# A change to a kernel

A Trainium2 kernel in raw Bass. Each change is traced through the code before it is run; then its result is given, and at the end why.

## The inputs

From the reference program:

~~~python
D_MODEL = 1024
BATCH = 1
SEQ = 512
DEPTH = 1
DEC_BATCH = 8
DEC_SEQ = 8
PAST_LEN = 2048
PAGE_SIZE = 128
MIX_W = D_MODEL
ATT_W = MIX_W // 2
SGU_W = MIX_W - ATT_W
N_ATT_HEADS = 8
D_V = ATT_W // N_ATT_HEADS
D_QK = D_V // 2
N_SGU_GROUPS = 8
SGU_GC = SGU_W // N_SGU_GROUPS
CHUNK = 128
IN_W = 3 * ATT_W + 2 * SGU_W
N_EXPERT_GROUPS = 4
EXPERTS_PER_GROUP = 4
N_EXPERTS = N_EXPERT_GROUPS * EXPERTS_PER_GROUP
TOP_K_IN_GROUP = 2
D_EXPERT = D_MODEL // 2
Q_BLOCK = 128
KV_PAGES_PER_STEP = 8
EPS = 1e-6
kernel_name = "hymba_diffattn_sgu_hmoe_step"
F32 = jnp.float32
_drawn_inputs = setup_inputs
def setup_inputs(seed: int = 0) -> dict:
    key = jax.random.key(seed)
    ks = iter(jax.random.split(key, 48))
    def nrm(shape, scale):
        return jax.random.normal(next(ks), shape, F32) * scale
    n_pages = PAST_LEN // PAGE_SIZE
    n_pool = (5 * DEC_BATCH * n_pages) // 4
    page_table = jax.random.permutation(next(ks), n_pool)[:DEC_BATCH * n_pages].reshape(DEC_BATCH, n_pages).astype(jnp.int32)
    L = DEPTH
    return {
        "x_prompt": nrm((BATCH, SEQ, D_MODEL), 1.0),
        "x_sample": nrm((DEC_BATCH, DEC_SEQ, D_MODEL), 1.0),
        "cache_k": nrm((L, n_pool, PAGE_SIZE, N_ATT_HEADS, 2 * D_QK), 1.0),
        "cache_v": nrm((L, n_pool, PAGE_SIZE, N_ATT_HEADS, D_V), 1.0),
        "page_table": page_table,
        "c_prompt": nrm((BATCH, D_MODEL), 1.0),
        "c_sample": nrm((DEC_BATCH, D_MODEL), 1.0),
        "w_ada": nrm((L, D_MODEL, 6 * D_MODEL), 0.5 * D_MODEL ** -0.5),
        "b_ada": nrm((L, 6 * D_MODEL), 0.02),
        "g_pre_mix": 1.0 + nrm((L, D_MODEL), 0.05),
        "g_post_mix": 1.0 + nrm((L, D_MODEL), 0.05),
        "g_pre_ffn": 1.0 + nrm((L, D_MODEL), 0.05),
        "g_post_ffn": 1.0 + nrm((L, D_MODEL), 0.05),
        "w_in": nrm((L, D_MODEL, IN_W), D_MODEL ** -0.5),
        "lam_q1": nrm((L, D_QK), 0.1),
        "lam_k1": nrm((L, D_QK), 0.1),
        "lam_q2": nrm((L, D_QK), 0.1),
        "lam_k2": nrm((L, D_QK), 0.1),
        "g_subln": 1.0 + nrm((L, D_V), 0.05),
        "sgu_ln_g": 1.0 + nrm((L, SGU_W), 0.05),
        "sgu_ln_b": nrm((L, SGU_W), 0.02),
        "sgu_ws": nrm((L, N_SGU_GROUPS, CHUNK, CHUNK), CHUNK ** -0.5),
        "sgu_bs": 1.0 + nrm((L, N_SGU_GROUPS, CHUNK), 0.02),
        "w_out": nrm((L, MIX_W, D_MODEL), MIX_W ** -0.5),
        "w_rg": nrm((L, D_MODEL, N_EXPERT_GROUPS), D_MODEL ** -0.5),
        "b_rg": nrm((L, N_EXPERT_GROUPS), 0.01),
        "w_re": nrm((L, D_MODEL, N_EXPERTS), D_MODEL ** -0.5),
        "b_re": nrm((L, N_EXPERTS), 0.01),
        "w_gate": nrm((L, N_EXPERTS, D_MODEL, D_EXPERT), D_MODEL ** -0.5),
        "w_up": nrm((L, N_EXPERTS, D_MODEL, D_EXPERT), D_MODEL ** -0.5),
        "w_down": nrm((L, N_EXPERTS, D_EXPERT, D_MODEL), D_EXPERT ** -0.5),
    }
def setup_inputs(seed=0):
    import zlib
    import numpy as np
    out = dict(_drawn_inputs(seed))
    spreads = {}
    factors = {'g_post_ffn': 4.085,
     'lam_q1': 3.72,
     'lam_k1': 4.334,
     'lam_q2': 3.919,
     'lam_k2': 3.804,
     'sgu_bs': 4.377,
     'b_re': 7.126}
    for name, (base, spread) in spreads.items():
        noise = np.random.default_rng([zlib.crc32(name.encode()), seed]).standard_normal(out[name].shape)
        drawn = base * np.exp(spread * noise) if base else spread * noise
        out[name] = __import__('jax').numpy.asarray(drawn.astype(out[name].dtype))
    for name, factor in factors.items():
        out[name] = (out[name] * factor).astype(out[name].dtype)
    return out
~~~

## The kernel

This version passes the check below. Parts that the changes do not touch are left out, as marked.

~~~python
import math
from contextlib import ExitStack
import numpy as np
import concourse.bass as bass
from concourse import mybir
ALU = mybir.AluOpType
ACT = mybir.ActivationFunctionType
F32 = mybir.dt.float32
I32 = mybir.dt.int32
AX = mybir.AxisListType.X
P = 128
D = 1024
KC = D // P
SEQ = 512
SB, ST, NS = 8, 8, 64
TOK = SEQ + NS
NT = 5
# ... lines 18 to 26 left out
BIG = 1e37
UNIT = 4096
MAIN = NE
FIXED = 2
WIDE = 7
HALF = P // 2
# ... lines 33 to 38 stand in the diff
    return e < FIXED or e % 2 == 0
def rows(t):
    return P if t < 4 else NS
def constant_table():
# ... lines 43 to 62 left out
    row = (p // 16) * ST + t
# ... lines 64 to 74 left out
    at, parts = {}, []
# ... lines 76 to 78 left out
        at[name] = (n, a.shape[1])
# ... lines 80 to 86 left out
class Layout:
    RING, X, HT, MP = 0, 6 * UNIT, 6 * UNIT + 5120, 6 * UNIT + 9728
    QKT, V, MIX, CST = MP + 4096, MP + 8704, MP + 11264, MP + 16384
    def __init__(self, sb, ps, where, ncst):
        self.sb, self.ps, self.where = sb, ps, where
# ... lines 92 to 97 left out
        self.mix = self.at(self.MIX, NT * D).rearrange("p (t n) -> p t n", t=NT)
        self.n_small = 0
    def at(self, off, n, p0=0, p1=P):
        return self.sb[p0:p1, off:off + n]
    def cst(self, name, p1=P):
        off, n = self.where[name]
        return self.at(self.CST + off, n, 0, p1)
    def take(self, n):
        off = self.small + self.n_small
        self.n_small += n
        return off
def chain(eng, sem, start=0):
    count = [start]
    def link(ins):
        count[0] += 1
        ins.then_inc(sem, 1)
        eng.wait_ge(sem, count[0])
    link.count = count
# ... lines 116 to 127 left out
ADA_SEQS = 9
# ... lines 129 to 132 left out
class Program:
    def __init__(self, nc, a, o, where, ncst, ctx):
# ... lines 135 to 137 left out
        self.PS = ctx.enter_context(nc.psum_tensor("ps", [P, 8, 512], F32))
        self.L = Layout(sb, self.PS, where, ncst)
        L = self.L
        self.ints = ctx.enter_context(nc.sbuf_tensor("ints", [P, 96], I32))
# ... lines 142 to 152 left out
        self.mod = nc.dram_tensor("mod_rows", (NS + 1, 6 * D), F32).ap()
        self.h2 = nc.dram_tensor("h2_rows", (TOK, D), F32).ap()
# ... lines 155 to 168 left out
        self.weights = self.lam[:, 100:110].rearrange("p (t j) -> p t j", t=NT)
        self.x1 = L.at(L.X, NT * D).rearrange("p (t n) -> p t n", t=NT)
    def sem(self, name):
        self.passing.append(self.nc.alloc_semaphore(name=name))
        return self.passing[-1]
    def stand_apart(self, eng):
        eng.sem_inc(self.apart, 1)
    def lasting(self, name):
        return self.ctx.enter_context(self.nc.semaphore(name))
# ... lines 178 to 181 left out
    def condition(self, block):
        nc, a, L, PS = self.nc, self.a, self.L, self.PS
# ... lines 184 to 188 left out
        ssq_done, rstd_done, xn_done, tr_done, ev_a, ev_d = (self.sem(n) for n in
                                                             ("ssq_done", "rstd_done", "xn_done", "tr_done",
                                                              "evac_act", "evac_dve"))
        dchain, pchain = self.sem("dve_chain_a"), self.sem("pool_chain_a")
# ... lines 193 to 205 left out
        c0 = L.X + 2048 + 256
# ... lines 207 to 341 left out
        PS, L = self.PS, self.L
# ... lines 343 to 345 left out
        PS, L = self.PS, self.L
# ... lines 347 to 353 left out
        PS, L = self.PS, self.L
# ... lines 355 to 360 left out
        PS, L = self.PS, self.L
# ... lines 362 to 377 left out
        bank, n = 7, ADA_SEQS if r else 32
# ... lines 379 to 406 left out
        nc, a, o, L, PS = self.nc, self.a, self.o, self.L, self.PS
        grp_done, evac_done, post_done, post_ev = (self.sem(n) for n in ("grp_done", "evac_done", "post_done",
                                                                         "post_evac"))
        bn_done, rs_done, vs_ready, u_done, k_out, v_out, vs_out, ln_in = (
            self.sem(n) for n in ("bn_done", "rs_done", "vs_ready", "u_done", "k_out", "v_out", "vs_out", "ln_in"))
        dchain, pchain = self.sem("dve_chain_b"), self.sem("pool_chain_b")
        lam_in, lam_sum, lam_exp = (self.sem(n) for n in ("lam_in", "lam_sum", "lam_exp"))
        self.grp_done, self.evac_done, self.post_ev, self.posts = grp_done, evac_done, post_ev, 3 * NT
        summed = self.sem("summed")
        half = L.mix[0:NS, 3, 0:512]
# ... lines 417 to 461 left out
                pool.tensor_tensor(self.stats[0:n, 11:12], self.stats[0:n, 10:11], L.cst("half", n)[:, 0:1],
                                   ALU.pow).then_inc(rs_done, 1)
# ... lines 464 to 651 left out
        pool.tensor_tensor(ss[0:r], ss[0:r], self.L.cst("half", r)[:, 0:n], ALU.pow).then_inc(done, 1)
    def attend_prompt(self, block):
        nc, a, L, PS = self.nc, self.a, self.L, self.PS
# ... lines 655 to 657 left out
        dchain, pchain, zeroed = self.sem("dve_chain_c"), self.sem("pool_chain_c"), self.sem("c_zeroed")
        n0 = L.X
        pb = [[L.at(n0 + 4096 + 1024 * i + 512 * j, 512) for j in range(2)] for i in range(3)]
        at = [L.at(n0 + 7168 + 512 * i, 512).rearrange("p (b q) -> p b q", b=4) for i in range(2)]
# ... lines 662 to 797 left out
    def attend_sample(self):
        nc, a, L, PS = self.nc, self.a, self.L, self.PS
# ... lines 800 to 804 left out
        dchain, own_st, rs_done, o_own = (self.sem("d_" + n) for n in ("setup", "own_st", "reciprocal", "o_own"))
        n0 = L.X
        past = L.at(n0, PAST)
        S = [L.at(n0 + 2048 + 2112 * i, 2112) for i in range(2)]
        kt = [L.at(n0 + 6272 + 2048 * i, 2048).rearrange("p (h n) -> p h n", h=HP) for i in range(2)]
        at = L.at(n0 + 10368, 17 * NS).rearrange("p (g n) -> p g n", g=17)
# ... lines 811 to 814 left out
        base = L.at(n0 + 12224, NS)
# ... lines 816 to 819 left out
        with nc.Block() as block:
# ... lines 821 to 864 left out
            def _(act):
# ... lines 866 to 874 left out
                def step(b, par, keys, vals):
# ... lines 876 to 893 left out
                    if keys:
                        act.wait_ge(m_ready, b + 1)
                        act.activation(S[par], S[par], ACT.Exp, bias=nm[:, par:par + 1],
                                       accum_out=sums[:, par:par + 1]).then_inc(exp_done, 1)
                looped(act, step)
            @block.vector
            def _(dve):
# ... lines 901 to 918 left out
                def bias_max(b, ch, par):
# ... lines 920 to 922 left out
                    dve.tensor_tensor_reduce(out=S[par][:, 512 * ch:512 * ch + n],
# ... lines 924 to 926 left out
                                             accum_out=mx[:, ch:ch + 1]).then_inc(s_read, 1)
# ... lines 928 to 982 left out
            def _(pe):
# ... lines 984 to 996 left out
                def scores(b, ch, par):
                    bank = PS[:, 4 + (par + ch) % 2, :]
# ... lines 999 to 1008 left out
                def weights(f, part, par):
# ... lines 1010 to 1025 left out
                def values(f):
# ... lines 1027 to 1031 left out
                    for half in range(2):
                        pe.wait_ge(self.pages_full[V_SLOT[half]], 16 + 16 * f)
# ... lines 1034 to 1075 left out
    def merge(self, block):
        nc, a, L, PS = self.nc, self.a, self.L, self.PS
# ... lines 1078 to 1086 left out
        self.table_done, self.order_done = table_done, self.sem("e_order")
        h2_ev2 = self.sem("e_h2_ev_dve")
        h2_out2 = self.h2_outs = [h2_out, self.sem("e_h2_out1")]
        dchain, pchain = self.sem("dve_chain_e"), self.sem("pool_chain_e")
        mod = [L.at(L.MP + D * i, D) for i in range(6)]
        g_post, g_pre = L.at(L.QKT + 2048, D), L.at(L.QKT + 3072, D)
        sq = L.at(L.QKT + 4096, 512, 0, NS)
        hv = [L.at(L.V + D * i, D) for i in range(2)]
        osb = L.at(L.V + 2048, 512, 0, NS)
        mixT = [L.at(L.HT + D * i, D).rearrange("p (k t) -> p k t", k=KC) for i in range(2)]
        h2T = [L.at(L.HT + 2048 + D * i, D).rearrange("p (k t) -> p k t", k=KC) for i in range(2)]
        st = self.stats
        ss8, ss1, ss2 = st[:, 16:24], self.ssq, self.rstd
        x_of = [a["x_prompt"][0, t * P:(t + 1) * P, :] for t in range(4)] + \
# ... lines 1101 to 1107 stand in the diff
            room[k] += n
            assert room[k] <= 512
            return v
        t4 = lambda x: x.rearrange("p (t n) -> p t n", t=NT)
        eg, ee = t4(take("eg", 20)), t4(take("ee", 20))
        og, o1, o2 = (t4(take(n, 20)) for n in ("og", "o1", "o2"))
        gm, gs, rk = take("gm", 5), take("gs", 5), take("rk", 5)
        m12 = take("m12", 10).rearrange("p (t j) -> p t j", t=NT)
        ws = take("ws", 5)
        hot_all = take("hot", 256)
        hot = hot_all[:, 0:240].rearrange("p (j t e) -> p j t e", j=3, t=NT)
        both = hot_all[:, 160:256]
# ... lines 1120 to 1123 left out
        slotf = take("slotf", 10).rearrange("p (t j) -> p t j", t=NT)
        eid = take("eid", OVER + 1)
        G = L.at(L.MIX, 10 * (NTILE + 1)).rearrange("p (n c) -> p n c", n=10)
        C = L.at(L.MIX + 272, 10 * NTILE).rearrange("p (n c) -> p n c", n=10)
        row, below = L.at(L.MIX + 536, 10), L.at(L.MIX + 548, 10)
        R = L.at(L.MIX + 640, 10 * P).rearrange("p (n r) -> p n r", n=10)
# ... lines 1130 to 1142 stand in the diff
            for i in range(NT):
                sp.wait_ge(x_in[i], 16)
# ... lines 1145 to 1179 stand in the diff
            act.dma_start(g_post, a["g_post_mix"].partition_broadcast(P)).then_inc(mod_in, 16)
            act.dma_start(mod[0], row_of(2)).then_inc(mod_in, 16)
            act.dma_start(self.x1[:, 0, :], x_of[0]).then_inc(x_in[0], 16)
            act.dma_start(g_pre, a["g_pre_ffn"].partition_broadcast(P)).then_inc(mod_in, 16)
            act.dma_start(mod[1], row_of(4)).then_inc(mod_in, 16)
            act.dma_start(mod[2], row_of(3)).then_inc(mod_in, 16)
            for t in range(1, NT):
                act.dma_start(self.x1[0:rows(t), t, :], x_of[t]).then_inc(x_in[t], 16)
            for b in range(SB):
                act.dma_start(osb[ST * b:ST * b + ST].rearrange("t (h d) -> t h d", h=H),
# ... lines 1190 to 1243 stand in the diff
                dve.tensor_tensor(mod[i][0:n], mod[i][0:n], g_post[0:n], ALU.mult)
                link(dve.scalar_tensor_tensor(mod[i + 1][0:n], mod[i + 1][0:n], 1.0, g_pre[0:n], ALU.add, ALU.mult))
            dve.wait_ge(self.table_in, 64)
            link(dve.memset(self.logits, 0.0))
# ... lines 1248 to 1285 stand in the diff
            def bc(x, k):
                return x.unsqueeze(2).to_broadcast([P, NT, k])
            def first_max(dst, vals, top):
                link(dve.tensor_tensor(dst, vals, bc(top, 4), ALU.is_equal))
                link(dve.tensor_tensor(dst, dst, L.cst("desc").unsqueeze(1).to_broadcast([P, NT, 4]), ALU.mult))
                link(dve.tensor_reduce(rk, dst, AX, ALU.max))
# ... lines 1292 to 1328 stand in the diff
            link.count[0] += 1
            link(dve.tensor_scalar(narrow, narrow, float(HALF), None, ALU.mult))
            dve.scalar_tensor_tensor(place, key, 2.0 * P, place, ALU.mult, ALU.add).then_inc(dchain, 1)
            link.count[0] += 1
# ... lines 1333 to 1336 left out
                link(dve.tensor_tensor(over, over, delta, ALU.add))
            link(dve.tensor_tensor(oa, over.unsqueeze(1).to_broadcast([P, NE, NE]),
                                   L.cst("earlier").rearrange("p (e f) -> p e f", e=NE), ALU.mult))
            link(dve.tensor_reduce(ovpre, oa, AX, ALU.add))
# ... lines 1341 to 1347 stand in the diff
            link(dve.tensor_tensor(prod, rank, prod, ALU.add))
# ... lines 1349 to 1354 stand in the diff
            link(dve.tensor_reduce(below, G, AX, ALU.add))
            dve.tensor_tensor(C, G[:, :, 0:NTILE], G[:, :, 1:], ALU.subtract)
            link(dve.scalar_tensor_tensor(row, below, -float(P), sl, ALU.mult, ALU.add))
            link(dve.tensor_scalar(row, row, float(P), None, ALU.add))
            dve.tensor_tensor(R, row.unsqueeze(2).to_broadcast([P, 10, P]),
                              L.cst("row").unsqueeze(1).to_broadcast([P, 10, P]), ALU.is_equal).then_inc(picks_done, 1)
            C4 = C.rearrange("p (t j) c -> p t j c", j=2)
            dve.tensor_tensor(C4, C4, L.cst("token").unsqueeze(2).unsqueeze(3).to_broadcast([P, NT, 2, NTILE]),
                              ALU.mult).then_inc(dchain, 1)
            link.count[0] += 1
# ... lines 1365 to 1372 stand in the diff
            link(dve.tensor_reduce(key, oa, AX, ALU.add))
            dve.tensor_copy(self.ints[:, 80:80 + NE], key).then_inc(self.order_done, 1)
            link(dve.tensor_tensor(ovpre, ovpre, over, ALU.add))
            ob = ovall[:, 0:OVER * NE].rearrange("p (j e) -> p j e", j=OVER)
            link(dve.tensor_tensor(ob, ovpre.unsqueeze(1).to_broadcast([P, OVER, NE]),
                                   L.cst("index").unsqueeze(2).to_broadcast([P, OVER, NE]), ALU.is_le))
            link(dve.tensor_reduce(eid[:, 0:OVER], ob, AX, ALU.add))
            link(dve.tensor_scalar_min(eid[:, 0:OVER], eid[:, 0:OVER], float(NE - 1)))
            link(dve.tensor_copy(eid[:, OVER:OVER + 1], ovpre[:, NE - 1:NE]))
# ... lines 1382 to 1446 stand in the diff
            pe.matmul(PS[:, 7, RK:RK + 96], L.cst("before"), both, start=True, stop=False)
            for d in range(1, NT + 1):
# ... lines 1449 to 1460 stand in the diff
        out = {}
        for name, size in (("xg", D), ("xT", D), ("sg", DE), ("h", DE), ("hT", DE), ("y", D)):
# ... lines 1463 to 1472 stand in the diff
        B = self.expert_buffers()
        full0 = [16 * (STATIC_USES[s] + (s in W_OUT)) for s in range(6)]
        def tile_of(name, par, k, n):
            return B[name][par][:, 0:k * n].rearrange("p (k t) -> p k t", k=k)
        def bank(b, n):
            return PS[:, b, 0:4 * n].rearrange("p (k t) -> p k t", k=4)
# ... lines 1479 to 1487 left out
        def _(sp):
            def store(e, par, n):
                sp.wait_ge(y_a, e + 1)
                sp.wait_ge(y_d, e + 1)
# ... lines 1492 to 1509 left out
        def _(pool):
            def gather(e, par, n):
                if differs(e, 0) and differs(e, 1):
                    pool.wait_ge(x_tr, e - 1)
                index = self.ints[:, 60 + par:61 + par]
                pool.tensor_copy(index, self.ints[:, bass.ds(e, 1)]).then_inc(ix_done, 1)
                pool.wait_ge(ix_done, e + 1)
# ... lines 1517 to 1526 stand in the diff
            looped(pool, step)
        @block.scalar
        def _(act):
            def evac_x(e, par, n):
                act.wait_ge(x_tr, e + 1)
                act.activation(tile_of("xT", par, KC, n)[:, 0:4, :], bank(2, n), ACT.Copy).then_inc(xt_a, 1)
            evac_x(0, 0, P)
            def step(e, par, here, ahead, n, before, after):
                if here:
                    act.wait_ge(g_done, e + 1)
                    if differs(e, 0) and differs(e, 1):
                        act.wait_ge(h_done, e - 1)
                    act.activation(B["sg"][par][0:n], PS[P - n:P, 0, :], ACT.Silu).then_inc(sg_done, 1)
                if ahead:
                    evac_x(e + 1, 1 - par, after)
                if differs(e, 0):
                    act.wait_ge(d_done, e)
                    if differs(e, 1) and differs(e, 2):
                        act.wait_ge(y_out[1 - par], 8 * (e - 1 - (1 - par)))
                    act.activation(B["y"][1 - par][0:before, 0:512], PS[0:before, 5, :], ACT.Copy).then_inc(y_a, 1)
                if here:
                    act.wait_ge(h_tr, e + 1)
                    act.activation(tile_of("hT", par, FC, n), bank(4, n), ACT.Copy).then_inc(ht_ev, 1)
# ... lines 1550 to 1559 stand in the diff
                    dve.wait_ge(u_done, e + 1)
                    if differs(e, 0) and differs(e, 1):
# ... lines 1562 to 1568 stand in the diff
                        dve.wait_ge(y_out[1 - par], 8 * (e - 1 - (1 - par)))
                    dve.tensor_copy(B["y"][1 - par][0:before, 512:1024], PS[P - before:P, 6, :]).then_inc(y_d, 1)
            looped(dve, step)
        @block.tensor
        def _(pe):
            def tokens(e, par, n):
                pe.wait_ge(xg_in[par], 16 + 8 * (e - par))
                if differs(e, 0):
                    pe.wait_ge(xt_a, e)
                    pe.wait_ge(xt_d, e)
                if n < P:
                    self.stand_apart(pe)
                for k in range(KC):
# ... lines 1582 to 1587 stand in the diff
            def gate_up(e, par, n):
                pe.wait_ge(xt_a, e + 1)
                pe.wait_ge(xt_d, e + 1)
                if differs(e, 0):
                    pe.wait_ge(h_done, e)
                x = tile_of("xT", par, KC, n)
                w_gate = weights(EXPERT[par][0], e, par, KC)
                if n == P:
# ... lines 1596 to 1601 stand in the diff
                        last = pe.matmul(PS[n:P, 0, :], x[:, k, :], w_gate[:, k, :], start=k == 0, stop=k == KC - 1)
                        if k == KC - 1:
                            last.then_inc(g_done, 1)
                    last = pe.matmul(PS[0:n, 1, :], x[:, k, :], w_up[:, k, :], start=k == 0, stop=k == KC - 1)
                last.then_inc(u_done, 1)
            def down(e, par, n):
                pe.wait_ge(ht_ev, e + 1)
                if differs(e, 0):
                    pe.wait_ge(y_a, e)
                    pe.wait_ge(y_d, e)
# ... lines 1612 to 1623 left out
                last.then_inc(d_done, 1)
            def step(e, par, here, ahead, n, before, after):
# ... lines 1626 to 1631 left out
                if here:
                    pe.wait_ge(h_done, e + 1)
                    if differs(e, 0):
                        pe.wait_ge(ht_ev, e)
# ... lines 1636 to 1640 left out
                    last.then_inc(h_tr, 1)
            tokens(0, 0, P)
            looped(pe, step)
    def later_tiles(self, block):
        nc, L, PS = self.nc, self.L, self.PS
        (ix, xg_in, x_tr, xt, gate, silu, h_done, h_tr, ht, down, y_ready, y_out, up) = (
            self.sem("g_" + n) for n in ("index", "xg_in", "x_tr", "xt", "gate", "silu", "h", "h_tr", "ht", "down",
                                         "y_ready", "y_out", "up"))
        B = self.expert_buffers()
        k3 = lambda x, k: x.rearrange("p (k t) -> p k t", k=k)
        xg, xT, sg, h, hT, y = (B[n][0] for n in ("xg", "xT", "sg", "h", "hT", "y"))
# ... lines 1652 to 1671 left out
        def _(pool):
            def tile(j):
                index = self.ints[:, 60:61]
                pool.tensor_copy(index, self.ints[:, bass.ds(j + MAIN, 1)]).then_inc(ix, 1)
# ... lines 1676 to 1730 left out
    def combine(self, block):
        nc, a, o, L = self.nc, self.a, self.o, self.L
        y_in = [self.sem(f"h_y_in{t}") for t in range(NT)]
        sq, rs, out_done, stored = (self.sem("h_" + n) for n in ("sq", "rs", "out", "stored"))
        dchain, pchain, y_done = self.sem("dve_chain_h"), self.sem("pool_chain_h"), self.sem("h_y")
# ... lines 1736 to 1750 left out
        def _(act):
# ... lines 1752 to 1756 left out
            for t in range(NT):
# ... lines 1758 to 1761 left out
                act.activation(yb[t][1][0:n], yb[t][0][0:n], ACT.Square,
                               accum_out=self.rstd[0:n, t:t + 1]).then_inc(sq, 1)
# ... lines 1764 to 1796 left out
def build(nc, a, o):
    where, table, _ = constant_table()
# ... lines 1799 to 1816 left out
    _, table, past = constant_table()
# ... lines 1818 to 1825 left out
~~~

## The check

Each version is built for the chip and then run in the instruction-level simulator with its race detector on. The run must end, and the outputs must be finite and agree with the reference within bounds. A version can fail by a data race, a semaphore race, a deadlock, NaN or inf, wrong values, a read of memory that it has not written, or a refusal by the build. The simulator fills memory that was never written with NaN and refuses most reads of bytes that still belong to an earlier tile.

## Change 1, to the kernel above

~~~diff
--- before.py
+++ after.py
@@ -33,6 +33,7 @@
 OVER = 10
 NTILE = MAIN + OVER
 COLS = (0, 64)
+ORDER = (0, 1, 2, 4, 3)
 def differs(b, value):
     return not isinstance(b, int) or b != value
 def wide(e):
@@ -1101,7 +1102,7 @@
             [a["x_sample"].rearrange("b t n -> (b t) n")]
         r0 = L.QKT + 4096
         buf = {}
-        def take(name, n, base=[r0, L.HT + 4096]):
+        def take(name, n, base=[r0, L.V + 2048]):
             room = buf.setdefault("", [0, 0])
             k = 0 if room[0] + n <= 512 else 1
             v = L.at(base[k] + room[k], n)
@@ -1130,13 +1131,18 @@
         self.ga_in = self.sem("e_ga_in")
         self.ga = [L.at(L.MIX + 2 * D + D * i, D) for i in range(3)]
         halves, summed = self.sem("e_halves"), self.sem("e_summed")
-        half = L.mix[0:NS, 3, 0:512]
+        half = L.at(L.V + 2048, 512, 0, NS)
+        first_row = L.at(L.HT, NT * P).rearrange("p (t c) -> p t c", t=NT)
+        first_done, first_index = self.sem("e_first"), self.sem("e_first_index")
+        self.first_ready = self.sem("e_first_ready")
         RK = 128
-        table_made = self.sem("e_table_made")
-        def proj_bank(t, c):
-            return 3 if c == 1 - t % 2 else (4 if c else 2)
-        def proj(t, n):
-            return PS[0:n, 2 + t % 2:4 + t % 2, :].rearrange("p b n -> p (b n)")
+        self.x_tr, self.xt_d = self.sem("f_x_tr"), self.sem("f_xt_d")
+        self.picks_done, self.table_made = picks_done, self.sem("e_table_made")
+        self.R, self.C = R, C
+        def proj_bank(i, c):
+            return 3 if c == 1 - i % 2 else (4 if c else 2)
+        def proj(i, n):
+            return PS[0:n, 2 + i % 2:4 + i % 2, :].rearrange("p b n -> p (b n)")
         @block.sync
         def _(sp):
             sp.wait_ge(mod_in, 16 * 5)
@@ -1145,35 +1151,35 @@
             for kind in range(3):
                 self.load_expert(sp, 0, 0, kind)
             self.load_expert(sp, 1, 1, 0)
-            sp.wait_ge(halves, 2)
+            sp.wait_ge(proj_done, 4)
             self.load_expert(sp, 1, 1, 1)
             self.load_expert(sp, 1, 1, 2)
         @block.gpsimd
         def _(pool):
             link = chain(pool, pchain)
-            for t in range(NT):
+            for i, t in enumerate(ORDER):
                 n = rows(t)
                 for s, ready, done in ((ss1, sq1, rs1), (ss2, sq2, rs2)):
-                    pool.wait_ge(ready, t + 1)
+                    pool.wait_ge(ready, i + 1)
                     self.power(pool, link, s[:, t:t + 1], 1, n, 1.0 / D, done)
-                if t == 1:
+                if i == 1:
                     pool.wait_ge(ss_ready, 1)
                     self.power(pool, link, ss8, H, NS, 1.0 / DV, ss_power)
         @block.scalar
         def _(act):
-            def evac_mix(t):
-                n = rows(t)
-                act.wait_ge(tr_done, t + 1)
-                if t >= 2:
-                    act.wait_ge(proj_done, t - 1)
-                act.activation(mixT[t % 2][:, 0:4, 0:n],
+            def evac_mix(i):
+                n = rows(ORDER[i])
+                act.wait_ge(tr_done, i + 1)
+                if i >= 2:
+                    act.wait_ge(proj_done, i - 1)
+                act.activation(mixT[i % 2][:, 0:4, 0:n],
                                PS[:, 0, :].rearrange("p (k t) -> p k t", k=4)[:, :, 0:n], ACT.Copy).then_inc(ev_a, 1)
-            def evac_h2(t):
-                m = rows(t)
-                act.wait_ge(h2_tr, t + 1)
-                if t >= 2:
-                    act.wait_ge(log_done, t - 1)
-                act.activation(h2T[t % 2][:, 0:4, 0:m],
+            def evac_h2(i):
+                m = rows(ORDER[i])
+                act.wait_ge(h2_tr, i + 1)
+                if i >= 2:
+                    act.wait_ge(log_done, i - 1)
+                act.activation(h2T[i % 2][:, 0:4, 0:m],
                                PS[:, 5, :].rearrange("p (k t) -> p k t", k=4)[:, :, 0:m], ACT.Copy).then_inc(h2_ev, 1)
             evac_mix(0)
             row_of = lambda c: self.mod[NS, c * D:(c + 1) * D].partition_broadcast(P)
@@ -1190,54 +1196,54 @@
                               self.o_sample[b].rearrange("(h t) d -> t h d", h=H)).then_inc(o_in, 16)
             for i, c in enumerate((2, 4, 3)):
                 act.dma_start(mod[3 + i][0:NS], self.mod[0:NS, c * D:(c + 1) * D]).then_inc(mod_in_s, 16)
-            for t in range(NT):
+            for i, t in enumerate(ORDER):
                 n = rows(t)
                 if t < 4:
-                    act.wait_ge(proj_done, t + 1)
+                    act.wait_ge(proj_done, sum(u < 4 for u in ORDER[:i + 1]))
                 else:
                     act.wait_ge(summed, 2)
-                if t >= 2:
-                    act.wait_ge(h2_tr, t - 1)
-                    act.wait_ge(h2_out2[t % 2], 16 * (t // 2))
-                act.activation(hv[t % 2][0:n], proj(t, n), ACT.Square, accum_out=ss1[0:n, t:t + 1]).then_inc(sq1, 1)
-                if t >= 1:
-                    evac_h2(t - 1)
-                if t + 1 < NT:
-                    evac_mix(t + 1)
-                act.wait_ge(x1_done, t + 1)
-                act.activation(hv[t % 2][0:n], self.x1[0:n, t, :], ACT.Square,
+                if i >= 2:
+                    act.wait_ge(h2_tr, i - 1)
+                    act.wait_ge(h2_out2[i % 2], 16 * (i // 2))
+                act.activation(hv[i % 2][0:n], proj(i, n), ACT.Square, accum_out=ss1[0:n, t:t + 1]).then_inc(sq1, 1)
+                if i >= 1:
+                    evac_h2(i - 1)
+                if i + 1 < NT:
+                    evac_mix(i + 1)
+                act.wait_ge(x1_done, i + 1)
+                act.activation(hv[i % 2][0:n], self.x1[0:n, t, :], ACT.Square,
                                accum_out=ss2[0:n, t:t + 1]).then_inc(sq2, 1)
-                act.wait_ge(h2_done, t + 1)
-                act.dma_start(self.h2[P * t:P * t + n, :], hv[t % 2][0:n]).then_inc(h2_out2[t % 2], 16)
+                act.wait_ge(h2_done, i + 1)
+                act.dma_start(self.h2[P * t:P * t + n, :], hv[i % 2][0:n]).then_inc(h2_out2[i % 2], 16)
             evac_h2(NT - 1)
             act.wait_ge(exp_in, 1)
             act.activation(eg, eg, ACT.Exp).then_inc(exp_out, 1)
             act.wait_ge(exp_in, 2)
-            act.activation(ee, ee, ACT.Exp).then_inc(exp_out, 1)
-            act.wait_ge(tr_done, NT)
+            act.activation(m12, m12, ACT.Exp).then_inc(exp_out, 1)
             act.dma_start(self.ga[0], self.mod[NS, 5 * D:6 * D].partition_broadcast(P)).then_inc(self.ga_in, 16)
             act.dma_start(self.ga[1][0:NS], self.mod[0:NS, 5 * D:6 * D]).then_inc(self.ga_in, 16)
             act.dma_start(self.ga[2], self.a["g_post_ffn"].partition_broadcast(P)).then_inc(self.ga_in, 16)
         @block.vector
         def _(dve):
             link = chain(dve, dchain)
-            def evac_mix(t):
-                n = rows(t)
-                dve.wait_ge(tr_done, t + 1)
-                if t >= 2:
-                    dve.wait_ge(proj_done, t - 1)
-                dve.tensor_copy(mixT[t % 2][:, 4:8, 0:n],
+            def evac_mix(i):
+                n = rows(ORDER[i])
+                dve.wait_ge(tr_done, i + 1)
+                if i >= 2:
+                    dve.wait_ge(proj_done, i - 1)
+                dve.tensor_copy(mixT[i % 2][:, 4:8, 0:n],
                                 PS[:, 1, :].rearrange("p (k t) -> p k t", k=4)[:, :, 0:n]).then_inc(ev_d, 1)
-            def evac_h2(t):
-                n = rows(t)
-                dve.wait_ge(h2_tr, t + 1)
-                if t >= 2:
-                    dve.wait_ge(log_done, t - 1)
-                dve.tensor_copy(h2T[t % 2][:, 4:8, 0:n],
+            def evac_h2(i):
+                n = rows(ORDER[i])
+                dve.wait_ge(h2_tr, i + 1)
+                if i >= 2:
+                    dve.wait_ge(log_done, i - 1)
+                dve.tensor_copy(h2T[i % 2][:, 4:8, 0:n],
                                 PS[:, 6, :].rearrange("p (k t) -> p k t", k=4)[:, :, 0:n]).then_inc(h2_ev2, 1)
-            def read_logits(t):
-                n = rows(t)
-                dve.wait_ge(log_done, t + 1)
+            def read_logits(i):
+                t = ORDER[i]
+                n = rows(t)
+                dve.wait_ge(log_done, i + 1)
                 dve.tensor_tensor(self.logits[0:n, t, :], PS[0:n, 7, 20 * t:20 * t + 20], self.b_r[0:n], ALU.add
                                   ).then_inc(log_read, 1)
             def modulation(i, n):
@@ -1248,38 +1254,40 @@
             evac_mix(0)
             dve.wait_ge(mod_in, 16 * 5)
             modulation(0, P)
-            for t in range(NT):
-                n = rows(t)
-                i = 0 if t < 4 else 3
+            for i, t in enumerate(ORDER):
+                n = rows(t)
+                m = 0 if t < 4 else 3
                 x1 = self.x1[0:n, t, :]
-                h = hv[t % 2][0:n]
+                h = hv[i % 2][0:n]
                 if t == 4:
-                    for c in range(2):
-                        bank = proj_bank(t, c)
-                        dve.wait_ge(halves, c + 1)
+                    for f, c in enumerate((i % 2, 1 - i % 2)):
+                        bank = proj_bank(i, c)
+                        dve.wait_ge(halves, f + 1)
                         link(dve.tensor_copy(half, PS[NS:P, bank, :]))
                         dve.tensor_tensor(PS[0:NS, bank, :], PS[0:NS, bank, :], half, ALU.add).then_inc(summed, 1)
-                        dve.wait_ge(summed, c + 1)
-                if t >= 1:
-                    evac_h2(t - 1)
-                if t + 1 < NT:
-                    evac_mix(t + 1)
-                dve.wait_ge(rs1, t + 1)
+                        dve.wait_ge(summed, f + 1)
+                if i >= 1:
+                    evac_h2(i - 1)
+                if i + 1 < NT:
+                    evac_mix(i + 1)
+                dve.wait_ge(rs1, i + 1)
                 dve.wait_ge(x_in[t], 16)
-                link(dve.scalar_tensor_tensor(h, proj(t, n), ss1[0:n, t:t + 1], mod[i][0:n], ALU.mult, ALU.mult))
+                link(dve.scalar_tensor_tensor(h, proj(i, n), ss1[0:n, t:t + 1], mod[m][0:n], ALU.mult, ALU.mult))
                 dve.tensor_tensor(x1, x1, h, ALU.add).then_inc(x1_done, 1)
-                if t >= 1:
-                    read_logits(t - 1)
-                dve.wait_ge(rs2, t + 1)
-                dve.wait_ge(x1_done, t + 1)
-                link(dve.scalar_tensor_tensor(h, x1, ss2[0:n, t:t + 1], mod[i + 1][0:n], ALU.mult, ALU.mult))
-                dve.tensor_tensor(h, h, mod[i + 2][0:n], ALU.add).then_inc(h2_done, 1)
-                if t == 1:
+                if i >= 1:
+                    read_logits(i - 1)
+                dve.wait_ge(rs2, i + 1)
+                dve.wait_ge(x1_done, i + 1)
+                link(dve.scalar_tensor_tensor(h, x1, ss2[0:n, t:t + 1], mod[m + 1][0:n], ALU.mult, ALU.mult))
+                dve.tensor_tensor(h, h, mod[m + 2][0:n], ALU.add).then_inc(h2_done, 1)
+                if i == 1:
                     dve.wait_ge(o_in, 16 * SB)
                     self.head_norm(dve, link, osb, sq, ss8, L.mix[0:NS, 4, 0:512], NS, ss_ready, ss_power, 1
                                    ).then_inc(mix_ready, 1)
                     dve.wait_ge(mod_in_s, 16 * 3)
                     modulation(3, NS)
+                if i == 3:
+                    link(dve.memset(both[:, 80:96], 0.0))
             evac_h2(NT - 1)
             read_logits(NT - 1)
             dve.wait_ge(log_read, NT)
@@ -1292,37 +1300,44 @@
                 link(dve.tensor_tensor(dst, dst, bc(rk, 4), ALU.is_equal))
             lg, le = self.logits[:, :, 0:4], self.logits[:, :, 4:20]
             link(dve.tensor_reduce(gm, lg, AX, ALU.max))
-            dve.tensor_tensor(eg, lg, bc(gm, 4), ALU.subtract).then_inc(exp_in, 1)
             first_max(og, lg, gm)
+            link(dve.memset(og[NS:P, 4, :], 0.0))
             by_group = lambda x: x.rearrange("p t (g j) -> p t g j", g=4)
             ogb = og.unsqueeze(3).to_broadcast([P, NT, 4, 4])
             link(dve.tensor_tensor(by_group(prod), by_group(le), ogb, ALU.mult))
             link(dve.tensor_reduce(ee, prod.rearrange("p t (g j) -> p t j g", g=4), AX, ALU.add))
-            link(dve.tensor_reduce(gs, ee, AX, ALU.max))
-            dve.tensor_tensor(ee, ee, bc(gs, 4), ALU.subtract).then_inc(exp_in, 1)
-            dve.wait_ge(exp_out, 2)
             link(dve.tensor_reduce(m12[:, :, 0], ee, AX, ALU.max))
             first_max(o1, ee, m12[:, :, 0])
-            link(dve.scalar_tensor_tensor(ee, o1, -2.0, ee, ALU.mult, ALU.add))
+            link(dve.scalar_tensor_tensor(ee, o1, -BIG, ee, ALU.mult, ALU.add))
             link(dve.tensor_reduce(m12[:, :, 1], ee, AX, ALU.max))
             first_max(o2, ee, m12[:, :, 1])
+            for j, oj in ((0, o1), (1, o2)):
+                link(dve.tensor_tensor(by_group(hot[:, j]), ogb, oj.unsqueeze(2).to_broadcast([P, NT, 4, 4]), ALU.mult))
+            dve.tensor_tensor(hot[:, 2], hot[:, 0], hot[:, 1], ALU.add).then_inc(hot_done, 1)
+            dve.tensor_tensor(eg, lg, bc(gm, 4), ALU.subtract).then_inc(exp_in, 1)
+            link(dve.tensor_tensor(m12[:, :, 1], m12[:, :, 1], m12[:, :, 0], ALU.subtract))
+            dve.memset(m12[:, :, 0], 0.0).then_inc(exp_in, 1)
+            dve.wait_ge(exp_out, 2)
+            link(dve.tensor_reduce(gs, eg, AX, ALU.add))
             link(dve.tensor_tensor(ws, m12[:, :, 0], m12[:, :, 1], ALU.add))
-            link(dve.tensor_reduce(gs, eg, AX, ALU.add))
             link(dve.tensor_tensor(ws, ws, gs, ALU.mult))
             link(dve.reciprocal(ws, ws))
-            link(dve.tensor_tensor(self.weights, m12, bc(ws, 2), ALU.mult))
-            link(dve.memset(both[:, 80:96], 0.0))
-            for j, oj in ((0, o1), (1, o2)):
-                link(dve.tensor_tensor(by_group(hot[:, j]), ogb, oj.unsqueeze(2).to_broadcast([P, NT, 4, 4]), ALU.mult))
-                link(dve.memset(hot[NS:P, j, 4, :], 0.0))
-            dve.tensor_tensor(hot[:, 2], hot[:, 0], hot[:, 1], ALU.add).then_inc(hot_done, 1)
+            dve.tensor_tensor(self.weights, m12, bc(ws, 2), ALU.mult).then_inc(dchain, 1)
+            link.count[0] += 1
             dve.wait_ge(rank_done, 1)
+            rank = PS[:, 7, RK:RK + 80].rearrange("p (t e) -> p t e", t=NT)
+            link(dve.scalar_tensor_tensor(rk.unsqueeze(2), rank[:, :, 0:1], 1.0, hot[:, 2, :, 0:1], ALU.add, ALU.mult))
+            dve.scalar_tensor_tensor(first_row, L.cst("row").unsqueeze(1).to_broadcast([P, NT, P]), 1.0,
+                                     rk.unsqueeze(2).to_broadcast([P, NT, P]), ALU.add, ALU.is_equal
+                                     ).then_inc(first_done, 1)
             total = PS[:, 7, RK + 80:RK + 96]
             oa = ovall.rearrange("p (e f) -> p e f", e=NE)
             link(dve.scalar_tensor_tensor(key, total, float(NE), L.cst("tie"), ALU.mult, ALU.add))
             link(dve.tensor_tensor(oa, key.unsqueeze(1).to_broadcast([P, NE, NE]),
                                    key.unsqueeze(2).to_broadcast([P, NE, NE]), ALU.is_gt))
             link(dve.tensor_reduce(key, oa, AX, ALU.add))
+            dve.wait_ge(first_index, 1)
+            dve.tensor_copy(self.ints[:, 0:1], PS[:, 0, 0:1]).then_inc(self.first_ready, 1)
             link(dve.tensor_scalar(narrow, key, FIXED + WIDE - 0.5, None, ALU.is_ge))
             dve.scalar_tensor_tensor(place, narrow, float(P * (2 - FIXED - 2 * WIDE + 1)), L.cst("place0"),
                                      ALU.mult, ALU.add).then_inc(dchain, 1)
@@ -1341,7 +1356,6 @@
             link(dve.tensor_scalar(delta, ovpre, float(P), float(P * (MAIN - 1)), ALU.mult, ALU.add))
             link(dve.tensor_tensor(delta, delta, narrow, ALU.add))
             link(dve.tensor_tensor(delta, delta, place, ALU.subtract))
-            rank = PS[:, 7, RK:RK + 80].rearrange("p (t e) -> p t e", t=NT)
             link(dve.tensor_tensor(prod, rank, narrow.unsqueeze(1).to_broadcast([P, NT, NE]), ALU.add))
             link(dve.tensor_scalar(prod, prod, float(P), None, ALU.is_ge))
             link(dve.tensor_tensor(prod, prod, delta.unsqueeze(1).to_broadcast([P, NT, NE]), ALU.mult))
@@ -1349,6 +1363,7 @@
             link(dve.tensor_tensor(prod, prod, place.unsqueeze(1).to_broadcast([P, NT, NE]), ALU.add))
             link(dve.tensor_tensor(hot[:, 0:2], hot[:, 0:2], prod.unsqueeze(1).to_broadcast([P, 2, NT, NE]), ALU.mult))
             link(dve.tensor_reduce(slotf.rearrange("p t j -> p j t"), hot[:, 0:2], AX, ALU.add))
+            self.expert_evac_x(dve, 0, 0, P)
             sl = slotf.rearrange("p t j -> p (t j)")
             link(dve.tensor_tensor(G, sl.unsqueeze(2).to_broadcast([P, 10, NTILE + 1]),
                                    L.cst("tilestart").unsqueeze(1).to_broadcast([P, 10, NTILE + 1]), ALU.is_ge))
@@ -1365,8 +1380,8 @@
             dve.wait_ge(dchain, link.count[0])
             dve.memset(C[NS:P, 8:10, :], 0.0).then_inc(picks_done, 1)
             dve.tensor_copy(self.ints[:, 32:42], sl)
-            dve.wait_ge(table_made, 1)
-            dve.tensor_copy(self.ints[:, 0:NTILE], PS[:, 6, 0:NTILE]).then_inc(table_done, 1)
+            dve.wait_ge(self.table_made, 1)
+            dve.tensor_copy(self.ints[:, 1:NTILE], PS[:, 6, 1:NTILE]).then_inc(table_done, 1)
             link(dve.tensor_tensor(oa, place.unsqueeze(1).to_broadcast([P, NE, NE]),
                                    L.cst("mainbase").unsqueeze(2).to_broadcast([P, NE, NE]), ALU.is_equal))
             link(dve.tensor_tensor(oa, oa, L.cst("row")[:, 0:NE].unsqueeze(1).to_broadcast([P, NE, NE]), ALU.mult))
@@ -1382,65 +1397,68 @@
             link(dve.tensor_copy(self.ints[:, 48:49 + OVER], eid))
         @block.tensor
         def _(pe):
-            def mix_tr(t):
-                n = rows(t)
-                if t >= 1:
-                    pe.wait_ge(ev_a, t)
-                    pe.wait_ge(ev_d, t)
+            def mix_tr(i):
+                t = ORDER[i]
+                n = rows(t)
+                if i >= 1:
+                    pe.wait_ge(ev_a, i)
+                    pe.wait_ge(ev_d, i)
                 if t == 4:
                     pe.wait_ge(mix_ready, 1)
                 for k in range(KC):
                     last = pe.transpose(PS[:, k // 4, (k % 4) * P:(k % 4) * P + n], L.mix[0:n, t, k::KC],
                                         L.cst("ident", n)[:, 0:n])
                 last.then_inc(tr_done, 1)
-            def h2_tr_of(t):
-                n = rows(t)
-                pe.wait_ge(h2_done, t + 1)
-                if t >= 1:
-                    pe.wait_ge(h2_ev, t)
-                    pe.wait_ge(h2_ev2, t)
+            def h2_tr_of(i):
+                t = ORDER[i]
+                n = rows(t)
+                pe.wait_ge(h2_done, i + 1)
+                if i >= 1:
+                    pe.wait_ge(h2_ev, i)
+                    pe.wait_ge(h2_ev2, i)
                 for k in range(KC):
-                    last = pe.transpose(PS[:, 5 + k // 4, (k % 4) * P:(k % 4) * P + n], hv[t % 2][0:n, k::KC],
+                    last = pe.transpose(PS[:, 5 + k // 4, (k % 4) * P:(k % 4) * P + n], hv[i % 2][0:n, k::KC],
                                         L.cst("ident", n)[:, 0:n])
                 last.then_inc(h2_tr, 1)
-            def logits_of(t):
-                n = rows(t)
-                pe.wait_ge(h2_ev, t + 1)
-                pe.wait_ge(h2_ev2, t + 1)
+            def logits_of(i):
+                t = ORDER[i]
+                n = rows(t)
+                pe.wait_ge(h2_ev, i + 1)
+                pe.wait_ge(h2_ev2, i + 1)
                 for c in COLS[:-(-n // 64)]:
                     for k in range(KC):
-                        last = pe.matmul(PS[c:c + 64, 7, 20 * t:20 * t + 20], h2T[t % 2][:, k, c:c + 64],
+                        last = pe.matmul(PS[c:c + 64, 7, 20 * t:20 * t + 20], h2T[i % 2][:, k, c:c + 64],
                                          self.w_r[:, k, :], start=k == 0, stop=k == KC - 1)
                 last.then_inc(log_done, 1)
             mix_tr(0)
-            for t in range(NT):
-                n = rows(t)
-                pe.wait_ge(ev_a, t + 1)
-                pe.wait_ge(ev_d, t + 1)
-                for i, c in enumerate((t % 2, 1 - t % 2)):
-                    if t == 0:
+            for i, t in enumerate(ORDER):
+                n = rows(t)
+                pe.wait_ge(ev_a, i + 1)
+                pe.wait_ge(ev_d, i + 1)
+                for f, c in enumerate((i % 2, 1 - i % 2)):
+                    if i == 0:
                         pe.wait_ge(self.ring_full[W_OUT[c]], 16 * STATIC_USES[W_OUT[c]] + 16)
-                    if t >= 2 - i:
-                        pe.wait_ge(x1_done, t - 1 + i)
+                    if i >= 2 - f:
+                        pe.wait_ge(x1_done, i - 1 + f)
                     w = L.ring[W_OUT[c]].rearrange("p (k n) -> p k n", k=KC)
                     if t < 4:
                         for k in range(KC):
-                            last = pe.matmul(PS[:, proj_bank(t, c), :], mixT[t % 2][:, k, :], w[:, k, :],
+                            last = pe.matmul(PS[:, proj_bank(i, c), :], mixT[i % 2][:, k, :], w[:, k, :],
                                              start=k == 0, stop=k == KC - 1)
                     else:
                         for k in range(KC // 2):
                             for c0, kk in ((0, k), (NS, k + KC // 2)):
-                                last = pe.matmul(PS[c0:c0 + NS, proj_bank(t, c), :], mixT[t % 2][:, kk, 0:NS],
+                                last = pe.matmul(PS[c0:c0 + NS, proj_bank(i, c), :], mixT[i % 2][:, kk, 0:NS],
                                                  w[:, kk, :], start=k == 0, stop=k == KC // 2 - 1)
                         last.then_inc(halves, 1)
                 if t < 4:
                     last.then_inc(proj_done, 1)
-                if t >= 1:
-                    h2_tr_of(t - 1)
-                if t + 1 < NT:
-                    mix_tr(t + 1)
-                if t >= 1:
-                    logits_of(t - 1)
+                if i >= 1:
+                    h2_tr_of(i - 1)
+                if i + 1 < NT:
+                    mix_tr(i + 1)
+                if i >= 1:
+                    logits_of(i - 1)
             h2_tr_of(NT - 1)
             logits_of(NT - 1)
             pe.wait_ge(hot_done, 1)
@@ -1449,12 +1467,12 @@
                 last = pe.matmul(PS[:, 7, RK + 16 * d:RK + 96], L.cst("ones"), both[:, 0:96 - 16 * d], start=False,
                                  stop=d == NT)
             last.then_inc(rank_done, 1)
-            pe.wait_ge(picks_done, 2)
-            for c in COLS:
-                for n in range(2 * NT):
-                    last = pe.matmul(PS[c:c + 64, 6, 0:NTILE], R[:, n, c:c + 64], C[:, n, :], start=n == 0,
-                                     stop=n == 2 * NT - 1)
-            last.then_inc(table_made, 1)
+            pe.wait_ge(first_done, 1)
+            for i, t in enumerate(ORDER):
+                n = rows(t)
+                last = pe.matmul(PS[:, 0, 0:1], first_row[0:n, t, :], L.cst("token", n)[:, t:t + 1],
+                                 start=i == 0, stop=i == NT - 1)
+            last.then_inc(first_index, 1)
     def expert_buffers(self):
         L = self.L
         n = L.HT
@@ -1463,10 +1481,15 @@
             out[name] = [L.at(n + size * i, size) for i in range(2)]
             n += 2 * size
         return out
+    def expert_evac_x(self, dve, e, par, n):
+        x = self.expert_buffers()["xT"][par][:, 0:KC * n].rearrange("p (k t) -> p k t", k=KC)
+        dve.wait_ge(self.x_tr, e + 1)
+        dve.tensor_copy(x[:, 4:8, :], self.PS[:, 3, 0:4 * n].rearrange("p (k t) -> p k t", k=4)).then_inc(self.xt_d, 1)
     def experts(self, block):
         nc, L, PS = self.nc, self.L, self.PS
-        (x_tr, xt_a, xt_d, g_done, u_done, sg_done, h_done, h_tr, ht_ev, d_done, y_a, y_d, ix_done) = (
-            self.sem("f_" + n) for n in ("x_tr", "xt_a", "xt_d", "gate", "up", "silu", "h", "h_tr", "ht_ev", "down",
+        x_tr, xt_d = self.x_tr, self.xt_d
+        (xt_a, g_done, u_done, sg_done, h_done, h_tr, ht_ev, d_done, y_a, y_d, ix_done) = (
+            self.sem("f_" + n) for n in ("xt_a", "gate", "up", "silu", "h", "h_tr", "ht_ev", "down",
                                          "y_a", "y_d", "index"))
         xg_in = [self.sem("f_xg_in0"), self.sem("f_xg_in1")]
         y_out = [self.sem("f_y_out0"), self.sem("f_y_out1")]
@@ -1517,10 +1540,11 @@
                 self.stand_apart(pool)
                 pool.indirect_dma_start(B["xg"][par][0:n], None, self.h2,
                                         bass.IndirectOffsetOnAxis(ap=index[0:n], axis=0)).then_inc(xg_in[par], 16)
-            pool.wait_ge(self.table_done, 1)
+            pool.wait_ge(self.first_ready, 1)
             pool.wait_ge(self.h2_outs[0], 48)
             pool.wait_ge(self.h2_outs[1], 32)
             gather(0, 0, P)
+            pool.wait_ge(self.table_done, 1)
             def step(e, par, here, ahead, n, before, after):
                 if ahead:
                     gather(e + 1, 1 - par, after)
@@ -1550,10 +1574,6 @@
             looped(act, step)
         @block.vector
         def _(dve):
-            def evac_x(e, par, n):
-                dve.wait_ge(x_tr, e + 1)
-                dve.tensor_copy(tile_of("xT", par, KC, n)[:, 4:8, :], bank(3, n)).then_inc(xt_d, 1)
-            evac_x(0, 0, P)
             def step(e, par, here, ahead, n, before, after):
                 if here:
                     dve.wait_ge(sg_done, e + 1)
@@ -1562,7 +1582,7 @@
                         dve.wait_ge(h_tr, e - 1)
                     dve.tensor_tensor(B["h"][par][0:n], B["sg"][par][0:n], PS[0:n, 1, :], ALU.mult).then_inc(h_done, 1)
                 if ahead:
-                    evac_x(e + 1, 1 - par, after)
+                    self.expert_evac_x(dve, e + 1, 1 - par, after)
                 if differs(e, 0):
                     dve.wait_ge(d_done, e)
                     if differs(e, 1) and differs(e, 2):
@@ -1582,6 +1602,13 @@
                     last = pe.transpose(PS[:, 2 + k // 4, (k % 4) * n:(k % 4 + 1) * n], B["xg"][par][0:n, k::KC],
                                         L.cst("ident", n)[:, 0:n])
                 last.then_inc(x_tr, 1)
+            def table():
+                pe.wait_ge(self.picks_done, 2)
+                for c in COLS:
+                    for n in range(2 * NT):
+                        last = pe.matmul(PS[c:c + 64, 6, 0:NTILE], self.R[:, n, c:c + 64], self.C[:, n, :],
+                                         start=n == 0, stop=n == 2 * NT - 1)
+                last.then_inc(self.table_made, 1)
             def weights(slot, e, par, k):
                 pe.wait_ge(self.ring_full[slot], full0[slot] + 16 + 8 * (e - par))
                 return L.ring[slot].rearrange("p (k n) -> p k n", k=k)
@@ -1596,6 +1623,8 @@
                     for k in range(KC):
                         last = pe.matmul(PS[:, 0, :], x[:, k, :], w_gate[:, k, :], start=k == 0, stop=k == KC - 1)
                     last.then_inc(g_done, 1)
+                if not differs(e, 0):
+                    table()
                 w_up = weights(EXPERT[par][1], e, par, KC)
                 for k in range(KC):
                     if n < P:
~~~

### Trace

1. Hunks in order.
 - `ORDER = (0, 1, 2, 4, 3)`: merge visits the sample tile fourth.
 - `take`: second scratch base moves from HT+4096 to V+2048.
 - `half` moves from mix tile 3 to V+2048. New: `first_row` at HT (640 columns), `first_done`, `first_index`, `first_ready`. `x_tr`, `xt_d`, `table_made`, `R`, `C` go on self.
 - SP: the wait before reloading the W_OUT slots becomes `proj_done` 4.
 - Pool, ACT, DVE and PE loops: position i for parity and counts, tile t for data.
 - ACT: the second Exp acts on `m12`; `tr_done` wait removed before the `ga` loads.
 - DVE: `both` memset at i == 3; routing works on raw logits; rank used early; `ints[:, 0:1]` from bank 0; the first `xT` evacuation moves into merge; table copy starts at column 1.
 - PE: table moves into expert 0's `gate_up`; five index matmuls into bank 0.
 - Pool: first gather waits `first_ready`, then waits `table_done`.

2. Addresses. HT is MP-4608, QKT is MP+4096, V is MP+8704, MIX is MP+11264. V is 2560 wide, so V+2048..2560 fits. Expert buffers run from HT for 9216: xg HT..2048, xT ..4096, sg ..5120, then h, hT, y ending at QKT+512. `sg[0]` covers HT+4096, the old scratch, which an early expert 0 would overwrite during routing; the new base lies outside every expert buffer. `hv` ends at V+2048.

3. Does `half` clash with `osb`, also V+2048? `osb` is consumed by `head_norm` on DVE at i=1, and `half` is written on DVE at i=3 after `halves`. PE reaches `halves` only through `mix_tr(3)`, which does `pe.wait_ge(mix_ready, 1)`. Ordered. The scratch tiles there are written after the loop.

4. The early `both` memset: takes before `hot` total 20+20+60+15+10+5 = 130, so `hot` sits at r0+130 and `both[:, 80:96]` at r0+370..386. That overlaps `sq`, whose use was i=1. `hot[:, 2]` is hot_all 160..240, so nothing later overwrites the zeros at 240..256. Closed.

5. Projection banks. i=0: 2,3; i=1: 3,4; i=3: c=1 in bank 4 first, then c=0 in bank 3; i=4: 2,3. DVE for tile 4 uses `enumerate((i % 2, 1 - i % 2))`, the PE order, so `halves` 1 means bank 4 on both sides. Bank reuse: at i=3, f=0 waits `x1_done` 2 (bank 4 from i=1), f=1 waits 3 (bank 3 from i=2). At i=4, bank 2 waits 3 and bank 3 waits 4. `x1_done` follows DVE's projection read, and `rs1` puts ACT's Square before it.

6. `proj_done` skips tile 4, reaching 1, 2, 3, 3, 4. `evac_mix(4)` needs position 2 and waits 3; `evac_mix(3)` waits 2. ACT's Square wait at i=4 is `sum(...)` = 4. SP's wait of 4 comes after tile 3's last matmul, issued after tile 4's; the Trainium skill's TensorE page says matmuls complete in program order. W_OUT is no longer read then.

7. Can the new order deadlock? PE i=2 calls `mix_tr(3)`, waiting `mix_ready`; DVE produces it at the end of i=1 with Pool's `ss_power`, without PE. At i=3, PE needs `ev_a` and `ev_d` 4, from ACT and DVE in their i=2. DVE then waits `halves`, adds, and evacuates h2 position 2, whose transpose PE issues after the halves. ACT waits `summed` 2. No circle. At i=4 ACT waits `h2_out2[0]` 32: positions 0 and 2. Pool's final 48 and 32 match three even and two odd positions.

8. The removed `tr_done` wait: ACT itself executed `evac_mix(4)`, which waits `tr_done` 5, before the `ga` loads. `half` no longer uses mix tile 3. Closed.

9. Routing. `og` is zeroed at rows 64..127 of tile 4 before `hot`, replacing the two hot memsets. `ee` gets -1e37 at the winner, finite. Weights become 1 and exp(l2-l1), over their sum times `gs`: the same ratio as before. `exp_in` 2 comes on the `m12[:, :, 0]` memset, after a linked write of the other column. ACT's in-place Exp is awaited by `exp_out` 2. `desc` keeps first-match selection.

10. Early index. `hot[:, 2]` carries `hot_done`, not the chain; does DVE read it unsafely? It first waits `rank_done`, which PE raises only after `hot_done`. `rk` = (rank+1)*hot for expert 0, and `first_row` tests row+1 == rk: unselected gives 0, never equal; overflow ranks drop out. One PSUM input, one SBUF input: legal. `first_row` overlaps `mixT[0]`, last read by PE before `rank_done`. The matmuls have K=128, 128, 128, 64, 128, start at i=0, stop at i=4; `token` is [P, NT] by its later broadcast. Bank 0 is free since PE waited `ev_a`, `ev_d` 5. Unfilled rows get zero, as in the table.

11. Is it the same index the table would give? That needs expert 0 at place 0; `place0` and `tie` are left out. The static `load_expert(sp, 0, 0, kind)` and FIXED = 2 fit it, since tile 0 was always run with expert 0's weights.

12. Gather. `xg[0]` overlaps `first_row`, but PE raised `first_index` after reading, DVE copied, and `first_ready` released Pool. x transposes use banks 2,3, drained after `x1_done`. `xT[0]` overlaps `h2T[0]`, last read by logits. Gate writes bank 0 after DVE's index copy, through xg, x_tr and xt_d.

13. Table in `gate_up(0)`: `not differs(e, 0)` holds only for the integer 0. DVE runs `expert_evac_x` (xt_d 1) before building R and C, so gate can go ahead, then PE waits `picks_done` 2; no cycle. Bank 6 is read by DVE before its expert steps, and `down(0)` needs `h_done` and `ht_ev`, after that read. Removing `evac_x(0, 0, P)` from the experts' DVE keeps one increment for e=0.

14. Would PE ask for tile 1's tokens before `gate_up(0)`? That would hang, since gather(1) waits `table_done`. The step's head is left out. ACT and DVE both handle tile e before evacuating e+1, which fits gate first. Merge and experts must also share one Block; the old cross-section wait on `table_done` suggests they do.

15. Weighing: no printed line shows a fault. The riskiest access is the gather into `xg[0]` over `first_row`, closed by `.then_inc(self.first_ready, 1)` after `dve.wait_ge(first_index, 1)`. What remains is a hang from PE's unseen step order, or wrong values from unseen constants. The forecast is a pass.

Verdict before the run: it passes the check (chance of passing: 82 in 100).

### Result

The version passed the check. It also gave the right result on a Trainium2 chip.

## Why change 1 passed

A near version failed with a data race:

~~~text
PsumBankConflict: PSUM bank conflict (core 0): PE WRITE(ps) and the earlier DVE READ(ps) both use PSUM bank 7, partitions 0-31, and nothing orders them: the earlier instruction is DVE instruction #693 and engine PE is only synchronized with DVE instructions through #692.
[cut]
~~~

From that version to this one:

~~~diff
--- before.py
+++ after.py
@@ -1338,5 +1338,5 @@
             link(dve.tensor_reduce(key, oa, AX, ALU.add))
             dve.wait_ge(first_index, 1)
-            dve.tensor_copy(self.ints[:, 0:1], PS[:, 7, RK + 96:RK + 97]).then_inc(self.first_ready, 1)
+            dve.tensor_copy(self.ints[:, 0:1], PS[:, 0, 0:1]).then_inc(self.first_ready, 1)
             link(dve.tensor_scalar(narrow, key, FIXED + WIDE - 0.5, None, ALU.is_ge))
             dve.scalar_tensor_tensor(place, narrow, float(P * (2 - FIXED - 2 * WIDE + 1)), L.cst("place0"),
@@ -1471,5 +1471,5 @@
             for i, t in enumerate(ORDER):
                 n = rows(t)
-                last = pe.matmul(PS[:, 7, RK + 96:RK + 97], first_row[0:n, t, :], L.cst("token", n)[:, t:t + 1],
+                last = pe.matmul(PS[:, 0, 0:1], first_row[0:n, t, :], L.cst("token", n)[:, t:t + 1],
                                  start=i == 0, stop=i == NT - 1)
             last.then_inc(first_index, 1)
~~~

The riskiest new access is the early index. Five PE matmuls run while DVE is still ranking, and DVE's ranking operands lie in bank 7: `rank`, and `total = PS[:, 7, RK + 80:RK + 96]`. The matmuls therefore need a bank DVE is not reading. `PS[:, 0, 0:1]` is one. Bank 0 held merge's transposes, and PE waited for `ev_a` and `ev_d` up to 5 before its last projection. DVE copies the result only after `dve.wait_ge(first_index, 1)`. The next writer, expert 0's gate matmul, is reached through `first_ready`, the gather, the transposes and `xt_d`.

The near version put the column at `RK + 96` of bank 7, bytes nobody else used in merge. PE's only gate is `pe.wait_ge(first_done, 1)`, raised by the `first_row` instruction. DVE's next instruction reads `total` from bank 7 and increments only the chain. The message fits: PE is synchronized through #692, and #693 is a DVE read of bank 7; likely #692 is the `first_row` write and #693 the `key` computation.

The rule, in the message and in the Trainium skill's PSUM page, is ordering by bank and quadrant, not by address. The page says such a collision returns wrong data on trn2; the near version's chip behaviour is not run.

The trace in hindsight. The forecast was right. Step 10 decided it with "Bank 0 is free since PE waited `ev_a`, `ev_d` 5", and step 12 closed the reuse of bank 0 by the gate matmul. Neither set down that DVE reads `total` in bank 7 just after `first_done`, which is why the bank matters. 

Steps 11 and 14 rested on left-out lines: expert 0's place, the head of PE's expert step, and merge sharing a Block with the experts. The pass settles the doubts about a hang there and about a wrong first index for the checked inputs.

To carry over. When a small matmul result is added beside another engine's ongoing PSUM reads, list what that engine reads just after the semaphore that releases the matmul, and compare bank and quadrant rather than columns.
